# A change to a kernel

A Trainium2 kernel in Tile. Each change is traced through the code before it is run; then its result is given, and at the end why.

## The reference

~~~python
import numpy as np
def setup_inputs():
    batch, seq, dim = 32, 2048, 2048
    return {
        "x": np.random.randn(batch, seq, dim).astype(np.float32),
        "residual": np.random.randn(batch, seq, dim).astype(np.float32),
        "gamma": np.ones(dim, dtype=np.float32),
        "eps": np.float32(1e-6),
    }
def reference(x: np.ndarray, residual: np.ndarray, gamma: np.ndarray,
              eps: float) -> np.ndarray:
    z = x + residual
    rms = np.sqrt(np.mean(z ** 2, axis=-1, keepdims=True) + eps)
    return (z / rms * gamma).astype(np.float32)
import numpy as _np_drawn
_drawn = setup_inputs
def setup_inputs():
    _np_drawn.random.seed(128762925)
    return _drawn()
~~~

## The kernel

This version passes the check below.

~~~python
from contextlib import ExitStack
import concourse.bass as bass
import concourse.tile as tile
from concourse import bass_utils, mybir
from concourse._compat import with_exitstack
@with_exitstack
def kernel_body(
    ctx: ExitStack,
    tc: tile.TileContext,
    x: bass.AP,
    residual: bass.AP,
    gamma: bass.AP,
    eps: float,
    out: bass.AP,
):
    nc = tc.nc
    P = nc.NUM_PARTITIONS
    fp32 = mybir.dt.float32
    Act = mybir.ActivationFunctionType
    mult = mybir.AluOpType.mult
    x_f = x.flatten_outer_dims()
    r_f = residual.flatten_outer_dims()
    o_f = out.flatten_outer_dims()
    n_rows, D = x_f.shape
    R = 7
    STEP = 4
    U = 16
    lead = [3, 5]
    n_full = (n_rows // P - sum(lead)) // R
    sizes = lead + [R] * n_full
    starts = [0]
    for k in sizes:
        starts.append(starts[-1] + P * k)
    assert starts[-1] == n_rows
    n_tiles = len(sizes)
    last = n_tiles - 1
    LO = 3
    n_iter = (last - LO) // 2
    HI = LO + 2 * n_iter
    assert n_iter >= 1
    def rows(t, i):
        k = sizes[i]
        return t[starts[i] : starts[i] + P * k, :].rearrange("(p r) m -> p r m", r=k)
    inv_d = 1.0 / float(D)
    def sb(name, shape):
        return ctx.enter_context(nc.sbuf_tensor(name, shape, fp32))
    def ps(name, shape):
        return ctx.enter_context(nc.psum_tensor(name, shape, fp32))
    sems = []
    def sem(name):
        sems.append(ctx.enter_context(nc.semaphore(name)))
        return sems[-1]
    ctx.enter_context(tc.tile_critical())
    z = [sb(f"z{p}", [P, R, D]) for p in range(2)]
    r_area = sb("r_area", [P, R + STEP, D])
    eps_tile = sb("eps_tile", [P, 1])
    ssq = [[sb(f"ssq{p}{h}", [P, 4]) for h in range(2)] for p in range(2)]
    rms = [[sb(f"rms{p}{h}", [P, 4]) for h in range(2)] for p in range(2)]
    rstd = [[sb(f"rstd{p}{h}", [P, 4]) for h in range(2)] for p in range(2)]
    tail_ssq = sb("tail_ssq", [P, R])
    tail_rms = sb("tail_rms", [P, R])
    tail_rstd = sb("tail_rstd", [P, R])
    sq_junk = ps("sq_junk", [P, D])
    gamma_tile = ps("gamma_tile", [P, D])
    names = ["x_in", "r_in", "s_out", "add_a", "add_b", "rms_a", "rms_b", "done"]
    ev = {k: [sem(f"{k}{p}") for p in range(2)] for k in names}
    x_tail = [sem(f"x_tail{k}") for k in range(4)]
    g_in = sem("g_in")
    dve = sem("dve_own")
    act = sem("act_own")
    s_tail = sem("s_tail")
    fin = sem("fin")
    tail_ev = {k: sem(f"tail_{k}") for k in ("add", "rms", "done")}
    tail = [(0, 2), (2, 4), (4, 6), (6, 7)]
    def entry(i):
        if i == 0:
            return R + STEP - sizes[0]
        return 0 if i % 2 else STEP
    def parts(i):
        if i == 0:
            return [(0, 2), (2, sizes[0])]
        k = sizes[i] if i < 2 else R
        return [(STEP, k), (0, STEP)] if i % 2 else [(0, R - STEP), (R - STEP, R)]
    class Turn:
        def __init__(self, i, it=None):
            self.i, self.it, self.p = i, it, i % 2
        def at(self, d):
            n = ((self.i + d) // 2 + 1) * U
            return n if self.it is None else self.it * (U // 2) + n
        def wait(self, eng, kind, d=0):
            eng.wait_ge(ev[kind][(self.i + d) % 2], self.at(d))
    def inc(ins, kind, i):
        return ins.then_inc(ev[kind][i % 2], U)
    def load_x(sp, t, d=0):
        i = t.i + d
        inc(sp.dma_start(out=z[i % 2][:, : sizes[i], :], in_=rows(x_f, i)), "x_in", i)
    def load_r(sp, t, d=0):
        i = t.i + d
        e = entry(i)
        inc(
            sp.dma_start(out=r_area[:, e : e + sizes[i], :], in_=rows(r_f, i)),
            "r_in",
            i,
        )
    def sp_turn(sp, t):
        i = t.i
        t.wait(sp, "done", -1)
        inc(
            sp.dma_start(out=rows(o_f, i - 1), in_=z[(i - 1) % 2][:, : sizes[i - 1], :]),
            "s_out",
            i - 1,
        )
        if i == last:
            return
        t.wait(sp, "add_a")
        load_r(sp, t, 1)
        t.wait(sp, "s_out", -1)
        if i + 1 == last:
            for k, (a, b) in enumerate(tail):
                sp.dma_start(
                    out=z[last % 2][:, a:b, :], in_=rows(x_f, last)[:, a:b, :]
                ).then_inc(x_tail[k], U)
        else:
            load_x(sp, t, 1)
    def add(v, i, a, b):
        e = entry(i)
        s = z[i % 2][:, a:b, :]
        return v.tensor_add(out=s, in0=s, in1=r_area[:, e + a : e + b, :])
    def scale(v, i, a, b, rs, c=0):
        for g in range(a, b):
            s = z[i % 2][:, g, :]
            ins = v.scalar_tensor_tensor(
                out=s,
                in0=s,
                scalar=rs[:, c + g - a : c + g - a + 1],
                in1=gamma_tile[:, :],
                op0=mult,
                op1=mult,
            )
        return ins
    def dve_turn(v, t, own):
        i, p = t.i, t.p
        t.wait(v, "x_in")
        t.wait(v, "r_in")
        (a0, b0), (a1, b1) = parts(i)
        inc(add(v, i, a0, b0), "add_a", i)
        inc(add(v, i, a1, b1), "add_b", i)
        for h, (a, b) in enumerate(parts(i)):
            n = b - a
            t.wait(v, "rms_a" if h == 0 else "rms_b")
            v.reciprocal(out=rstd[p][h][:, :n], in_=rms[p][h][:, :n]).then_inc(dve, U)
            v.wait_ge(dve, own(i, h))
            ins = scale(v, i, a, b, rstd[p][h])
        inc(ins, "done", i)
    class Chain:
        def __init__(self, eng, s):
            self.eng, self.s, self.n, self.base = eng, s, 0, None
        def wait(self):
            if self.n:
                self.eng.wait_ge(self.s, self.n if self.base is None else self.base + self.n)
        def next(self, ins):
            ins.then_inc(self.s, 1)
            self.n += 1
    def act_part(s, chain, src, a, b, sq, rm):
        for g in range(a, b):
            if g > a:
                chain.wait()
            chain.next(
                s.activation(
                    out=sq_junk[:, :],
                    in_=src[:, g, :],
                    func=Act.Square,
                    accum_out=sq[:, g - a : g - a + 1],
                )
            )
        chain.wait()
        return s.activation(
            out=rm, in_=sq[:, : b - a], func=Act.Sqrt, bias=eps_tile[:, :], scale=inv_d
        )
    def act_turn(s, t, chain):
        i, p = t.i, t.p
        for h, (a, b) in enumerate(parts(i)):
            chain.wait()
            t.wait(s, "add_a" if h == 0 else "add_b")
            inc(
                act_part(s, chain, z[p], a, b, ssq[p][h], rms[p][h][:, : b - a]),
                "rms_a" if h == 0 else "rms_b",
                i,
            )
    stage = r_area[:, 5:7, :].rearrange("p r m -> p (r m)")
    stage = stage.rearrange("p (a b) -> p a b", a=16)[:, :, : D // 16]
    def sync_program(sp):
        load_x(sp, Turn(0))
        load_r(sp, Turn(0))
        sp.wait_ge(tail_ev["add"], 1)
        for q in range(4):
            sp.dma_start(
                out=stage[32 * q : 32 * q + 1],
                in_=gamma.partition_broadcast(1).rearrange("p (a b) -> p a b", a=16),
            ).then_inc(g_in, U)
        load_r(sp, Turn(1))
        load_x(sp, Turn(1))
        for i in range(1, n_tiles):
            sp_turn(sp, Turn(i))
        for k, (a, b) in enumerate(tail):
            sp.wait_ge(tail_ev["done"], k + 1)
            sp.dma_start(
                out=rows(o_f, last)[:, a:b, :], in_=z[last % 2][:, a:b, :]
            ).then_inc(s_tail, U)
    def vector_program(v):
        v.memset(eps_tile[:, :], float(eps))
        v.memset(stage, 0.0).then_inc(tail_ev["add"], 1)
        v.wait_ge(g_in, 4 * U)
        v.stream_shuffle(gamma_tile[:, :].rearrange("p (a b) -> p a b", a=16), stage, [0] * 32)
        for i in range(LO):
            dve_turn(v, Turn(i), lambda i, h: (2 * i + h + 1) * U)
        with v.Fori(0, 2 * n_iter, 2) as it:
            for i in range(LO, LO + 2):
                dve_turn(v, Turn(i, it), lambda i, h: it * (2 * U) + (2 * i + h + 1) * U)
        for i in range(HI, last):
            dve_turn(v, Turn(i), lambda i, h: (2 * i + h + 1) * U)
        base = 2 * last * U
        t = Turn(last)
        t.wait(v, "r_in")
        def tail_scale(k):
            a, b = tail[k]
            v.wait_ge(tail_ev["rms"], k + 1)
            v.reciprocal(out=tail_rstd[:, a:b], in_=tail_rms[:, a:b]).then_inc(dve, U)
            v.wait_ge(dve, base + (k + 1) * U)
            scale(v, last, a, b, tail_rstd, a).then_inc(tail_ev["done"], 1)
        for k, (a, b) in enumerate(tail):
            v.wait_ge(x_tail[k], U)
            add(v, last, a, b).then_inc(tail_ev["add"], 1)
            if k:
                tail_scale(k - 1)
        tail_scale(len(tail) - 1)
    def scalar_program(s):
        chain = Chain(s, act)
        for i in range(LO):
            act_turn(s, Turn(i), chain)
        with s.Fori(0, 2 * n_iter, 2) as it:
            n = chain.n
            chain.base = it * R
            for i in range(LO, LO + 2):
                act_turn(s, Turn(i, it), chain)
            assert chain.n - n == 2 * R
        chain.base = None
        chain.n = n + 2 * R * n_iter
        for i in range(HI, last):
            act_turn(s, Turn(i), chain)
        for k, (a, b) in enumerate(tail):
            chain.wait()
            s.wait_ge(tail_ev["add"], k + 2)
            act_part(
                s, chain, z[last % 2], a, b, tail_ssq[:, a:b], tail_rms[:, a:b]
            ).then_inc(tail_ev["rms"], 1)
    sync_program(nc.sync)
    vector_program(nc.vector)
    scalar_program(nc.scalar)
    nc.gpsimd.wait_ge(ev["s_out"][(last - 1) % 2], ((last - 1) // 2 + 1) * U)
    nc.gpsimd.wait_ge(s_tail, U * len(tail))
    ids = [a.num for a in sems]
    assert ids == list(range(ids[0], ids[0] + len(ids)))
    nc.gpsimd.sem_clear(range(ids[0], ids[-1] + 1))
_INS = ['x', 'residual', 'gamma', 'eps']
_OUTS = [((32, 2048, 2048), 'float32')]
_NUMBERS = {'eps': 9.999999974752427e-07}
def kernel(**inputs):
    import numpy as _np
    import concourse.bacc as _bacc
    import concourse.tile as _tile
    from concourse import mybir as _mybir
    from concourse.bass_utils import run_bass_kernel_spmd as _run
    nc = _bacc.Bacc("TRN2", target_bir_lowering=False, num_devices=1)
    arrays, args = {}, []
    for name in _INS:
        if name in _NUMBERS:
            args.append(_NUMBERS[name])
            continue
        a = _np.ascontiguousarray(inputs[name])
        if a.dtype.kind in "iu":
            a = a.astype(_np.int64)
        arrays[f"in_{name}_dram"] = a
        args.append(nc.dram_tensor(f"in_{name}_dram", a.shape, _mybir.dt.from_np(a.dtype), kind="ExternalInput").ap())
    for i, (shape, dtype) in enumerate(_OUTS):
        dt = _mybir.dt.from_np(_np.dtype(dtype))
        args.append(nc.dram_tensor(f"out_{i}_dram", shape, dt, kind="ExternalOutput").ap())
    with _tile.TileContext(nc) as tc:
        kernel_body(tc, *args)
    r = _run(nc, [arrays], core_ids=[0])
    got = tuple(r.results[0][f"out_{i}_dram"] for i in range(len(_OUTS)))
    return got[0]
~~~

## The check

Each version is built for the chip and then run in the instruction-level simulator with its race detector on. The run must end, and the outputs must be finite and agree with the reference within bounds. A version can fail by a data race, a semaphore race, a deadlock, NaN or inf, wrong values, a read of memory that it has not written, or a refusal by the build. The simulator fills memory that was never written with NaN and refuses most reads of bytes that still belong to an earlier tile. Tile gives a tile its slot at its first write; tiles of one tag take their slots in the order in which the code first writes them, while other ready work may be reordered; a deadlock over slots is found when the kernel is built.

## Change 1, to the kernel above

~~~diff
--- before.py
+++ after.py
@@ -25,13 +25,21 @@
     R = 7
     STEP = 4
     U = 16
-    lead = [3, 5]
-    n_full = (n_rows // P - sum(lead)) // R
+    lead = [3, 4]
+    n_full = (n_rows // P - sum(lead) - 1) // R
     sizes = lead + [R] * n_full
     starts = [0]
-    for k in sizes:
-        starts.append(starts[-1] + P * k)
+    for i, k in enumerate(sizes):
+        starts.append(starts[-1] + P * k + (P if i == 1 else 0))
     assert starts[-1] == n_rows
+    sp_patches = [(0, 16, 0, 3), (0, 4, 1, 3), (0, 3, 2, 3)]
+    pool_patches = [(5, 2, 2, 1), (8, 8, 2, 3), (5, 11, 1, 3)]
+    first_row = {}
+    n = starts[1] + P * sizes[1]
+    for q in sp_patches + pool_patches:
+        first_row[q] = n
+        n += q[1] * q[3]
+    assert n == starts[2]
     n_tiles = len(sizes)
     last = n_tiles - 1
     LO = 3
@@ -41,6 +49,13 @@
     def rows(t, i):
         k = sizes[i]
         return t[starts[i] : starts[i] + P * k, :].rearrange("(p r) m -> p r m", r=k)
+    def patch_rows(t, q):
+        n = first_row[q]
+        return t[n : n + q[1] * q[3], :].rearrange("(p r) m -> p r m", r=q[3])
+    def patch(area, q):
+        e, n, j, r = q
+        p = 8 * e + j
+        return area[p : p + 8 * (n - 1) + 1 : 8, STEP : STEP + r, :]
     inv_d = 1.0 / float(D)
     def sb(name, shape):
         return ctx.enter_context(nc.sbuf_tensor(name, shape, fp32))
@@ -57,6 +72,7 @@
     ssq = [[sb(f"ssq{p}{h}", [P, 4]) for h in range(2)] for p in range(2)]
     rms = [[sb(f"rms{p}{h}", [P, 4]) for h in range(2)] for p in range(2)]
     rstd = [[sb(f"rstd{p}{h}", [P, 4]) for h in range(2)] for p in range(2)]
+    tiny = sb("tiny", [16, 64])
     tail_ssq = sb("tail_ssq", [P, R])
     tail_rms = sb("tail_rms", [P, R])
     tail_rstd = sb("tail_rstd", [P, R])
@@ -69,7 +85,13 @@
     dve = sem("dve_own")
     act = sem("act_own")
     s_tail = sem("s_tail")
-    fin = sem("fin")
+    clean = [sem(f"clean{k}") for k in range(2)]
+    m_in = sem("m_in")
+    m_out = sem("m_out")
+    n_q = len(pool_patches)
+    q_in = [sem(f"q_in{k}") for k in range(2 * n_q)]
+    q_out = [sem(f"q_out{k}") for k in range(n_q)]
+    t_in = [sem(f"t_in{k}") for k in range(3 * n_q)]
     tail_ev = {k: sem(f"tail_{k}") for k in ("add", "rms", "done")}
     tail = [(0, 2), (2, 4), (4, 6), (6, 7)]
     def entry(i):
@@ -79,8 +101,7 @@
     def parts(i):
         if i == 0:
             return [(0, 2), (2, sizes[0])]
-        k = sizes[i] if i < 2 else R
-        return [(STEP, k), (0, STEP)] if i % 2 else [(0, R - STEP), (R - STEP, R)]
+        return [(STEP, R), (0, STEP)] if i % 2 else [(0, R - STEP), (R - STEP, R)]
     class Turn:
         def __init__(self, i, it=None):
             self.i, self.it, self.p = i, it, i % 2
@@ -110,11 +131,18 @@
             "s_out",
             i - 1,
         )
+        if i == 2:
+            for q in sp_patches:
+                sp.dma_start(out=patch_rows(o_f, q), in_=patch(z[1], q)).then_inc(m_out, U)
         if i == last:
             return
         t.wait(sp, "add_a")
         load_r(sp, t, 1)
         t.wait(sp, "s_out", -1)
+        if i == 2:
+            sp.wait_ge(m_out, len(sp_patches) * U)
+            for k in q_out:
+                sp.wait_ge(k, U)
         if i + 1 == last:
             for k, (a, b) in enumerate(tail):
                 sp.dma_start(
@@ -140,10 +168,18 @@
         return ins
     def dve_turn(v, t, own):
         i, p = t.i, t.p
-        t.wait(v, "x_in")
-        t.wait(v, "r_in")
+        if i == 1:
+            v.wait_ge(m_in, 2 * len(sp_patches) * U)
+            for k in q_in:
+                v.wait_ge(k, U)
+        else:
+            t.wait(v, "x_in")
+            t.wait(v, "r_in")
         (a0, b0), (a1, b1) = parts(i)
         inc(add(v, i, a0, b0), "add_a", i)
+        if i == 1:
+            t.wait(v, "x_in")
+            t.wait(v, "r_in")
         inc(add(v, i, a1, b1), "add_b", i)
         for h, (a, b) in enumerate(parts(i)):
             n = b - a
@@ -187,7 +223,7 @@
                 "rms_a" if h == 0 else "rms_b",
                 i,
             )
-    stage = r_area[:, 5:7, :].rearrange("p r m -> p (r m)")
+    stage = z[0][:, 3:5, :].rearrange("p r m -> p (r m)")
     stage = stage.rearrange("p (a b) -> p a b", a=16)[:, :, : D // 16]
     def sync_program(sp):
         load_x(sp, Turn(0))
@@ -198,6 +234,10 @@
                 out=stage[32 * q : 32 * q + 1],
                 in_=gamma.partition_broadcast(1).rearrange("p (a b) -> p a b", a=16),
             ).then_inc(g_in, U)
+        for k, t, area in ((0, r_f, r_area), (1, x_f, z[1])):
+            sp.wait_ge(clean[k], 1)
+            for q in sp_patches:
+                sp.dma_start(out=patch(area, q), in_=patch_rows(t, q)).then_inc(m_in, U)
         load_r(sp, Turn(1))
         load_x(sp, Turn(1))
         for i in range(1, n_tiles):
@@ -210,6 +250,7 @@
     def vector_program(v):
         v.memset(eps_tile[:, :], float(eps))
         v.memset(stage, 0.0).then_inc(tail_ev["add"], 1)
+        v.memset(r_area[:, STEP:R, :], 0.0).then_inc(clean[0], 1)
         v.wait_ge(g_in, 4 * U)
         v.stream_shuffle(gamma_tile[:, :].rearrange("p (a b) -> p a b", a=16), stage, [0] * 32)
         for i in range(LO):
@@ -254,13 +295,46 @@
             act_part(
                 s, chain, z[last % 2], a, b, tail_ssq[:, a:b], tail_rms[:, a:b]
             ).then_inc(tail_ev["rms"], 1)
+    def pool_program(g):
+        g.memset(z[1][:, STEP:R, :], 0.0).then_inc(clean[1], 1)
+        turn = 0
+        g.wait_ge(clean[0], 1)
+        g.wait_ge(clean[1], 1)
+        def patches(move):
+            nonlocal turn
+            at = 0
+            for m, q in enumerate(pool_patches):
+                n = (q[0] - at) % 16
+                if n:
+                    c = slice(4 * turn, 4 * turn + (4 if n > 1 else 1))
+                    g.dma_start(out=tiny[:n, c], in_=x_f[:n, c]).then_inc(t_in[turn], U)
+                    turn += 1
+                move(m, q)
+                at = (q[0] + q[1]) % 16
+            assert at == 0
+        for k, t, area in ((0, r_f, r_area), (n_q, x_f, z[1])):
+            patches(
+                lambda m, q: g.dma_start(
+                    out=patch(area, q), in_=patch_rows(t, q)
+                ).then_inc(q_in[k + m], U)
+            )
+        Turn(1).wait(g, "done")
+        patches(
+            lambda m, q: g.dma_start(
+                out=patch_rows(o_f, q), in_=patch(z[1], q)
+            ).then_inc(q_out[m], U)
+        )
+        for k in q_in + q_out + t_in[:turn]:
+            g.wait_ge(k, U)
     sync_program(nc.sync)
+    pool_program(nc.gpsimd)
     vector_program(nc.vector)
     scalar_program(nc.scalar)
     nc.gpsimd.wait_ge(ev["s_out"][(last - 1) % 2], ((last - 1) // 2 + 1) * U)
     nc.gpsimd.wait_ge(s_tail, U * len(tail))
     ids = [a.num for a in sems]
     assert ids == list(range(ids[0], ids[0] + len(ids)))
+    nc.gpsimd.dma_reset(range(ids[0], ids[-1] + 1))
     nc.gpsimd.sem_clear(range(ids[0], ids[-1] + 1))
 _INS = ['x', 'residual', 'gamma', 'eps']
 _OUTS = [((32, 2048, 2048), 'float32')]
~~~

### Trace

**1. Hunks.**
- Sizes: `lead` becomes [3, 4]; 128 rows after tile 1 go to six patches via `first_row`.
- `patch_rows`, `patch`: DRAM rows, and partition-strided views at slots 4 to 4+r.
- `tiny` [16, 64] in SBUF.
- `fin` removed; `clean`, `m_in`, `m_out`, `q_in`, `q_out`, `t_in` added.
- `parts`: odd tiles always give (4,7),(0,4).
- `sp_turn` at i=2: patch stores from `z[1]`; waits on `m_out`, `q_out`.
- `dve_turn` at i=1: split waits.
- `stage` moves from `r_area[:, 5:7]` to `z[0][:, 3:5]`.
- SP: patch loads after `clean[k]`.
- DVE: memset of `r_area[:, 4:7]`.
- `pool_program`: memset of `z[1][:, 4:7]`, filler DMAs, patch loads and stores.
- `dma_reset` before `sem_clear`.

**2. Counts.** 512 rows per partition; n_full = (512−7−1)//7 = 72; 7+1+504 = 512. Patch rows: 48+12+9+2+24+33 = 128, so both asserts hold. n_tiles 74, last 73, n_iter 35, HI 73, as before, where (512−8)//7 = 72.

**3. Do patches overlap or leave the tensor?** p = 8e+j, step 8.
- (0,16,0,3): 0..120, j=0.
- (0,4,1,3): 1..25, e 0–3; (5,11,1,3): 41..121, e 5–15.
- (0,3,2,3): 2..18, e 0–2; (5,2,2,1): 42, 50; (8,8,2,3): 66..122.

They are disjoint and under 128. The step sits in dim 0, which is where the Trainium skill, "DMA: Bandwidth & Descriptors", says the partition is taken from. Whether the builder accepts a step of 8 partitions on a DMA the Trainium skill does not say; the one-row rule concerns compute engines.

**4. Fillers.** One `patches` call: at=0, n=5, at=7; n=1, at=0; n=5, at=0. Three fillers per call, nine in all, matching `t_in` of 3·3. Columns run 0:4, 4:5, 8:12 … 32:36, under 64 and disjoint. `tiny` is never read. The n=1 filler moves one element, legal in shape. `tiny` adds 256 bytes per partition to 200 KiB of large tiles: small growth.

**5. Turn 1 inputs.** `add` over (4,7) reads `z[1][:, 4:7]` and `r_area[:, 4:7]` (entry(1)=0) on all partitions. Writers: the two memsets, then the patches. SP waits `clean[0]` before the r patches and `clean[1]` before the x patches; Pool waits for both, its own memset included. DVE waits `m_in` ≥ 96, the full total of six DMAs, and each `q_in` ≥ 16. The Pool memset reaches DVE through `clean[1]` and `m_in`. Unpatched rows hold 0, giving sqrt(eps), a reciprocal near 1000 and a finite product. The second add (0,4) follows `x_in1` ≥ 16 and `r_in1` ≥ 16. Tile 1's loads write slots 0:4 only.

**6. `r_area` reuse.** entry(0) = 8, so tile 0 uses 8:11, clear of 4:7. `load_r` for tile 2 writes 4:11 after `add_a1`, the read of 4:7, and the DVE wait `add_a` covers; 8:11 was read in turn 0, and `done0` precedes. `load_r(Turn(1))` writes 0:4, which no longer overlaps `stage`. Tile 3's load writes 0:7 after `add_a` of tile 2, unchanged in form.

**7. ACT counts.** Turn 1 now adds 7 chain increments, not 5; `Chain` counts them itself and `n` is taken at loop entry. `n` per part is at most 4, the width of `ssq`. The `dve` counts keep two per turn.

**8. Patch stores.** SP stores after `done1` (`t.wait(sp, "done", -1)` at i=2); Pool after `Turn(1).wait(g, "done")`, 16. The next writer of `z[1]` is tile 3's load, after `s_out1`, `m_out` ≥ 48 and every `q_out`. No cycle: Pool needs only `done1`, which needs nothing from SP's turn 2. Could `done1` pass 16 to 32 before Pool waits? The increment to 32 needs tile 3's load, which needs `q_out`, issued after Pool's wait. Closed.

**9. `stage` against tile 0.** `z[0][:, 3:5]` is 4096 floats, viewed as 16×256 and cut to 128. Tile 0's load writes `z[0][:, :3]`: disjoint. Memset precedes the gamma DMAs through `tail_ev["add"]`; the shuffle waits `g_in` ≥ 64.

**10. Who overwrites `stage` next, and is the shuffle's read finished?** Tile 2's load writes `z[0][:, :7]` in `sp_turn(1)`, after waits on `done0`, `add_a1`, `s_out0`. `stream_shuffle` carries no increment. The order must come from later DVE instructions. `done0` is raised by the last `scale` of turn 0, after `v.wait_ge(dve, own(i, h))` on two later reciprocals, and that scale reads `gamma_tile`, the shuffle's output. DVE's queue is strict FIFO; the Trainium skill, "VectorE: DVE Perf Modes", warns that back-to-back ops are not a visibility fence but that an intervening op or semaphore removes the hazard. Here two adds, two reciprocals with semaphore waits and three scales follow the shuffle on DVE, and the waits on those later reciprocals cover it, so the shuffle's read is finished when `done0` fires. The same chain is what makes `gamma_tile` valid. The new distance is longer than the old one, where `load_r` of tile 2 overwrote slots 5:7 after the same `done0` wait.

**11. Neighbours.** On DVE the new memset sits between the `stage` memset and the shuffle, touching different bytes. The `eps_tile` memset reaches ACT through `add_a0`. The DVE memset of `r_area[:, 4:7]` precedes its DVE read through `clean[0]` and `m_in`. GpSimd touches only SBUF. Shared-port contention blocks, it does not corrupt.

**12. Semaphores at the end.** Pool waits `q_in`, `q_out`, all nine `t_in`, then `s_out0` and `s_tail`. `m_in` and `m_out` were fully waited by DVE and SP before the tail stores that raise `s_tail`. `clean[k]` waits all precede. Each Pool DMA owns its semaphore, waited at the full 16. About 60 semaphores are allocated contiguously: 16+4+4+2+2+6+3+9+3 = 49 exactly. `dma_reset` takes a semaphore range after all DMAs are waited; its body is not printed.

**13. Weighing.** No unordered access, short count or cycle was found. The riskiest new access is tile 2's load over `stage` in `z[0][:, 3:5]`, closed by `t.wait(sp, "done", -1)` in turn 1; next is tile 3's load over the patch stores, closed by the `m_out` and `q_out` waits. The remaining exposure is a build refusal of strided-partition DMAs or `dma_reset`, which no printed line shows. The version should pass.

Verdict before the run: it passes the check (chance of passing: 72 in 100).

### Result

The version passed the check.

## Why change 1 passed

A near version failed with a semaphore race:

~~~text
SemaphoreRace: Pool (I-853) drains, which waits for semaphore $128  to reach 96, the software DGE's count for the DMAs it queued on it, but the semaphore is at 0 after being decremented or cleared by Pool (I-850) without a dma_reset: on hardware Pool is still waiting (dma_reset the semaphore before clearing it).
~~~

From that version to this one (the hunks that bear on the fault; 2 others are left out):

~~~diff
--- before.py
+++ after.py
@@ -89,7 +89,8 @@
     m_in = sem("m_in")
     m_out = sem("m_out")
-    q_in = sem("q_in")
-    q_out = sem("q_out")
-    t_in = sem("t_in")
+    n_q = len(pool_patches)
+    q_in = [sem(f"q_in{k}") for k in range(2 * n_q)]
+    q_out = [sem(f"q_out{k}") for k in range(n_q)]
+    t_in = [sem(f"t_in{k}") for k in range(3 * n_q)]
     tail_ev = {k: sem(f"tail_{k}") for k in ("add", "rms", "done")}
     tail = [(0, 2), (2, 4), (4, 6), (6, 7)]
@@ -301,22 +304,27 @@
             nonlocal turn
             at = 0
-            for q in pool_patches:
+            for m, q in enumerate(pool_patches):
                 n = (q[0] - at) % 16
                 if n:
                     c = slice(4 * turn, 4 * turn + (4 if n > 1 else 1))
-                    g.dma_start(out=tiny[:n, c], in_=x_f[:n, c]).then_inc(t_in, U)
+                    g.dma_start(out=tiny[:n, c], in_=x_f[:n, c]).then_inc(t_in[turn], U)
                     turn += 1
-                move(q)
+                move(m, q)
                 at = (q[0] + q[1]) % 16
             assert at == 0
-        for t, area in ((r_f, r_area), (x_f, z[1])):
+        for k, t, area in ((0, r_f, r_area), (n_q, x_f, z[1])):
             patches(
-                lambda q: g.dma_start(out=patch(area, q), in_=patch_rows(t, q)).then_inc(q_in, U)
+                lambda m, q: g.dma_start(
+                    out=patch(area, q), in_=patch_rows(t, q)
+                ).then_inc(q_in[k + m], U)
             )
         Turn(1).wait(g, "done")
         patches(
-            lambda q: g.dma_start(out=patch_rows(o_f, q), in_=patch(z[1], q)).then_inc(q_out, U)
+            lambda m, q: g.dma_start(
+                out=patch_rows(o_f, q), in_=patch(z[1], q)
+            ).then_inc(q_out[m], U)
         )
-        g.wait_ge(t_in, turn * U)
+        for k in q_in + q_out + t_in[:turn]:
+            g.wait_ge(k, U)
     sync_program(nc.sync)
     pool_program(nc.gpsimd)
@@ -327,4 +335,5 @@
     ids = [a.num for a in sems]
     assert ids == list(range(ids[0], ids[0] + len(ids)))
+    nc.gpsimd.dma_reset(range(ids[0], ids[-1] + 1))
     nc.gpsimd.sem_clear(range(ids[0], ids[-1] + 1))
 _INS = ['x', 'residual', 'gamma', 'eps']
~~~

The change gives Pool its first DMAs, and their semaphores `q_in`, `q_out` and `t_in` fall inside the range that the closing `sem_clear` wipes. The deciding rule comes from the message: a semaphore on which the software DGE queued DMAs must get a `dma_reset` before it is cleared, or Pool's drain keeps waiting for the queued count.

In the near version all six Pool patch loads raised one `q_in`, 6·16 = 96, the count in the message. So `$128` is likely `q_in`, I-850 likely the `sem_clear`, and I-853 a drain after it. The passing version adds `nc.gpsimd.dma_reset(range(ids[0], ids[-1] + 1))` over the same range, directly before the clear.

The `sem_clear` also stands in the original kernel. There every DMA was issued from `nc.sync`, so Pool had queued nothing on any semaphore.

The split into one semaphore per Pool DMA comes with the same edit. Shared semaphores plus `dma_reset` alone: not run. The hang on hardware is the message's statement; the simulator pass settles nothing about the chip.

The trace in hindsight. Step 12 touched the deciding line but treated `dma_reset` as an unknown, and step 13 listed it as a refusal risk. It is the line that keeps the clear safe, so the real risk was not identified; that step rested on an unprinted body.

Step 5 holds: sqrt(eps) is near 0.001, so its reciprocal is near 1000. Step 10 holds: `done0` fires when the third scale of turn 0 completes, so three scales run between the shuffle and it. Its account of the old slots 5:7 holds too: `load_r(sp, Turn(1))` wrote 0:5, and tile 2 was the next to write them, at 4:11 after `done0`. Step 6 is false in "no longer overlaps `stage`": the old load of tile 1 wrote 0:5 and the old `stage` was 5:7, so the two never overlapped. Step 12's "About 60 semaphores" is false: 49.

The result settles that partition-step-8 DMAs and `dma_reset` build.

To carry over. When a change adds DMAs issued from GpSimd to a kernel that ends in `sem_clear`, check that every semaphore those DMAs increment gets a `dma_reset` before the clear, besides being waited to its full count.
